# A change to a kernel

A Trainium2 kernel in raw Bass. Each change is traced through the code before it is run; then its result is given, and at the end why.

## The inputs

From the reference program:

~~~python
D_MODEL = 1024
BATCH = 1
SEQ = 512
DEPTH = 1
DEC_BATCH = 8
DEC_SEQ = 8
PAST_LEN = 4096
PAGE_SIZE = 128
MIX_WIDTH = D_MODEL
SB_HEAD_DIM = 64
SB_WIDTH = MIX_WIDTH // 2
SB_HEADS = SB_WIDTH // SB_HEAD_DIM
SB_SCALE = SB_HEAD_DIM ** -0.5
SB_BIAS_INIT = -7.0
CONV_CH = MIX_WIDTH - SB_WIDTH
CONV_GROUP_DIM = 64
CONV_GROUPS = CONV_CH // CONV_GROUP_DIM
CONV_K = 3
IN_WIDTH = 3 * SB_WIDTH + 3 * CONV_CH
N_MEM = 256
CA_HEADS = 4
CA_HEAD_DIM = 128
CA_WIDTH = CA_HEADS * CA_HEAD_DIM
CA_SCALE = CA_HEAD_DIM ** -0.5
D_FF = ((8 * D_MODEL // 3 + 255) // 256) * 256
BLOCK_Q = 128
EPS = 1e-6
kernel_name = "hymba_stickbreak_shortconv_decode_step"
~~~

The reference program's inputs, by name, type and shape:

~~~text
x_prompt: float32 [1, 512, 1024]
x_sample: float32 [8, 8, 1024]
mem_prompt: float32 [1, 256, 1024]
cache_sb_k: float32 [1, 320, 128, 8, 64]
cache_sb_v: float32 [1, 320, 128, 8, 64]
cache_mem_k: float32 [1, 8, 256, 4, 128]
cache_mem_v: float32 [1, 8, 256, 4, 128]
state_conv: float32 [1, 8, 2, 512]
page_table: int32 [8, 32]
g_mix: float32 [1, 1024]
w_in: float32 [1, 1024, 3072]
sb_bias: float32 [1, 8]
w_conv: float32 [1, 3, 512]
g_attn_out: float32 [1, 512]
g_conv_out: float32 [1, 512]
w_out: float32 [1, 1024, 1024]
g_mem: float32 [1, 1024]
g_ca: float32 [1, 1024]
w_cq: float32 [1, 1024, 512]
w_ck: float32 [1, 1024, 512]
w_cv: float32 [1, 1024, 512]
w_co: float32 [1, 512, 1024]
g_ffn: float32 [1, 1024]
w_gate: float32 [1, 1024, 2816]
w_up: float32 [1, 1024, 2816]
w_down: float32 [1, 2816, 1024]
g_final: float32 [1024]
~~~

## The kernel

This version passes the check below. Parts that the changes do not touch are left out, as marked.

~~~python
from contextlib import ExitStack
import numpy as np
import concourse.bass as bass
from concourse import mybir
F32 = mybir.dt.float32
F32R = mybir.dt.float32r
I32 = mybir.dt.int32
ALU = mybir.AluOpType
ACT = mybir.ActivationFunctionType
AX = mybir.AxisListType
P = 128
D = 1024
KD = D // P
SEQ = 512
# ... lines 15 to 17 left out
T = SEQ + NS
HALF = T // 2
HEADS, HD = 8, 64
HP = HEADS * HD // P
CH = 512
KC = CH // P
PAGES = 32
NMEM = 256
MT = NMEM // P
CAH = 4
# ... lines 28 to 32 left out
SLOTW = 256
# ... lines 34 to 36 left out
def hybrid_layer(nc, x_p, x_s, mem, ck, cv, cmk, cmv, st_conv, ptab, g_mix, w_in, sb_bias, w_conv,
# ... lines 38 to 41 left out
    with ctx:
# ... lines 43 to 51 left out
        def at(name, shape, off, dt=F32):
            return nc.alloc_sbuf_tensor_at(name, [P] + shape, dt, offset=off)
        def sem(name):
            return ctx.enter_context(nc.semaphore(name))
        R_X, R_H, R_P = region(KD * T * 4), region(2 * KD * T * 4), region(24 * T * 4)
        R_W, R_M, R_K = region(6 * 8192), region(16384), region(8192)
        R_V, R_C, R_R = region(14336), region(4096), region(2304 + 1024 + 1024 + 320)
# ... lines 59 to 61 left out
        pT = at("pT", [24, T], R_P)
        w_raw = [at(f"w_raw{i}", [8, SLOTW], R_W + i * 8192) for i in range(2)]
        w_hi = [at(f"w_hi{i}", [8, SLOTW], R_W + (4 - 2 * i) * 8192, F32R) for i in range(2)]
# ... lines 65 to 68 left out
        cs = at("cs", [KC, 18], R_R + 4352)
        x_sq = at("x_sq", [D], R_P)
        x_dg = at("x_dg", [5, P], R_P + 4096)
        x_tok = at("x_tok", [5, D], R_P + 18432)
        mT = at("mT", [KD, NMEM], R_K)
        m_dg = at("m_dg", [MT, P], R_P + 6656)
        m_tok = at("m_tok", [MT, D], R_V)
        st_rows = at("st_rows", [CH], R_V + 8192)
        vec_rows = at("vec_rows", [P], R_V + 10240)
        m_hi = at("m_hi", [KD, NMEM], R_M, F32R)
        m_lo = at("m_lo", [KD, NMEM], R_M + 8192, F32R)
        mkT = at("mkT", [CAH, NMEM], R_K)
        mv_tok = at("mv_tok", [MT, CH], R_K + 4096)
        v_tok = at("v_tok", [5, CH], R_V)
        mvT = at("mvT", [CAH, NMEM], R_V + 10240)
# ... lines 84 to 90 stand in the diff
        beta = at("beta", [2, SEQ], R_P + T_B * T * 4)
        om = at("om", [2, SEQ], R_P + T_B * T * 4 + 4096)
        aw = at("aw", [2, SEQ], R_P + T_U * T * 4)
        awT = at("awT", [2, 4, P], R_P + T_U * T * 4 + 4096)
        run = at("run", [2, SEQ + 1], R_M)
        q_fix = at("q_fix", [SEQ], R_M + 4224)
        k_fix = at("k_fix", [SEQ], R_M + 6272)
        v_fix = at("v_fix", [4, P], R_M + 8320)
        q_bd = at("q_bd", [2, HP, 32], R_M + 10368)
        beta_s = at("beta_s", [SEQ], R_M + 11392)
        om_s = at("om_s", [SEQ], R_M + 13440)
        aw_s = at("aw_s", [SEQ], R_H + 32768)
        awT_s = at("awT_s", [4, P], R_H + 34816)
        zeros = at("zeros", [32], region(128))
        run_s = at("run_s", [SEQ + 1], region(2080))
# ... lines 106 to 108 left out
        kT = at("kT", [2, HP, SEQ], R_W + 32768)
        sq_a = at("sq_a", [KC, T], R_P)
        caq = at("caq", [CAH, T], R_P)
        caoT = at("caoT", [CAH, T], R_P + CAH * T * 4)
        R_CA = R_P + 2 * CAH * T * 4
        prob = at("prob", [2, 4, NMEM], R_CA)
        probT = at("probT", [2, MT, SEQ], R_CA + 8192)
# ... lines 116 to 119 left out
        mem_off = [R_M + i * 4096 for i in range(4)] + [R_V + i * 4096 for i in range(3)] + \
# ... lines 121 to 125 left out
        f_hi = at("f_hi", [12, T], R_P, F32R)
        f_lo = at("f_lo", [12, T], R_P + 12 * T * 4, F32R)
# ... lines 128 to 131 left out
        y_rows = at("y_rows", [5, D], R_P)
# ... lines 133 to 141 left out
        stT = at("stT", [KC, 2 * BS], R_C + 3520)
# ... lines 143 to 150 left out
        def tiled(ap, f=P):
            return ap.rearrange("p (a f) -> p a f", f=f)
        def kview(w):
            return w[0].rearrange("(k p) n -> p k n", p=P)
        views = {"inb": kview(w_in)[:, :, T_B * P:], "in": kview(w_in), "ck": kview(w_ck), "cv": kview(w_cv), "out": kview(w_out),
                 "cq": kview(w_cq), "co": kview(w_co), "gate": kview(w_gate), "up": kview(w_up),
                 "down": kview(w_down)}
        STAGES = [("inb", 8, 3), ("in", 8, 3), ("ck", 8, 1), ("cv", 8, 1), ("out", 8, 2), ("cq", 8, 1), ("co", 4, 2),
                  ("gu0", 8, 6), ("down0", 6, 4), ("gu1", 8, 5), ("down1", 5, 4)]
        FF0 = (0, 12)
        NAMES = [name for name, _, _ in STAGES]
        KN = {name: kn for name, kn, _ in STAGES}
        PAIRS = {name: pairs for name, _, pairs in STAGES}
        SLOT0 = {name: sum(2 * p for _, _, p in STAGES[:i]) for i, name in enumerate(NAMES)}
        s_id, s_x = sem("identity_loaded"), [sem(f"x_loaded{i}") for i in range(3)]
        s_const, s_m, s_pt = sem("consts_loaded"), sem("mem_loaded"), sem("ptab_loaded")
        s_set = sem("ones_and_token_set")
        s_tr, s_ev = sem("unit_transposed"), [sem("bank4_copied"), sem("bank5_copied")]
# ... lines 169 to 175 stand in the diff
        s_hi = {n: sem(f"operand_hi_{n}") for n in ("inb", "ck", "out", "cq", "co", "gu0")}
        NORMS = ["inb", "ck", "att", "conv", "cq", "gu0", "fin"]
        s_acc = {n: sem(f"square_added_{n}") for n in ("out", "co", "down1")}
        s_sq = {n: sem(f"squares_{n}") for n in NORMS}
        s_sum = {n: sem(f"sums_{n}") for n in NORMS}
        s_ms = {n: sem(f"meansq_{n}") for n in NORMS}
        s_rt = {n: sem(f"root_{n}") for n in NORMS}
        s_evac = {n: sem(f"evacuated_{n}") for n in NAMES}
        s_dve = sem("vector_step")
        s_out, s_kv_out = sem("outputs_stored"), sem("kv_rows_stored")
        s_conv, s_cs = sem("conv_done"), sem("conv_rows_staged")
        s_sig = sem("sigmoid_done")
        s_h, s_hid = sem("hidden_step"), sem("hidden_ready")
        s_y, s_sq_early, s_mix = sem("y_rstd"), sem("early_squares"), sem("mixer_scaled")
        p_ = {n: sem(f"prompt_{n}") for n in ("qk_fixed", "bias_fixed", "v_fixed", "score", "beta", "om", "scan", "weight", "tr",
                                              "copied_a", "copied_d", "out", "out_copied")}
        m_ = {n: sem(f"sample_{n}") for n in ("queries", "k_copied_a", "k_copied_d", "score", "beta",
                                              "om", "run", "weight", "tr", "tr_copied", "pv",
                                              "rows", "rows_tr", "rows_copied")}
        s_kp = [sem("k_pages0"), sem("k_pages1")]
        s_vp = [sem("v_pages0"), sem("v_pages1")]
        s_ktr = sem("k_page_transposed")
        c_ = {n: sem(f"cross_{n}") for n in ("score", "max", "exp", "prob", "tr", "tr_copied", "out", "out_copied",
                                             "queries", "zeroed", "rows", "rows_tr")}
        s_cmk, s_cmv = sem("mem_k_loaded"), [sem("mem_v_loaded0"), sem("mem_v_loaded1")]
        steps, grants = [0], [0]
        def step(dve, ins):
            steps[0] += 1
            ins.then_inc(s_dve, 1)
            dve.wait_ge(s_dve, steps[0])
        def grant(semaphore, n):
            grants[0] += 1
            nc.vector.memset(token[0:1, grants[0]:grants[0] + 1], 0.0).then_inc(semaphore, n)
        units = []
        def batch(pairs_):
            a = len(units)
            units.extend(pairs_)
            return range(a, len(units))
        def rows_of(m):
            return P if m < NB else NS
        def to_tokens(src, k0, m, dst):
            r = rows_of(m)
            return [src[:, k0 + j, m * P:m * P + r] for j in range(4)], tiled(dst[0:r, :])
        U_X = batch([([x_tok[0:rows_of(m), m, (4 * kh + j) * P:(4 * kh + j + 1) * P] for j in range(4)],
                      xT[:, 4 * kh:4 * kh + 4, m * P:m * P + rows_of(m)]) for m in range(5) for kh in range(2)])
        U_VEC = batch([([vec_rows[0:NVEC, :]], cvec[:, :].rearrange("p (a f) -> p a f", a=1)),
                       ([st_rows[0:2 * BS, j * P:(j + 1) * P] for j in range(4)], stT[:, :, :])])
        U_M = batch([([m_tok[:, m, (4 * kh + j) * P:(4 * kh + j + 1) * P] for j in range(4)],
# ... lines 224 to 231 stand in the diff
        U_Y = batch([to_tokens(yT, 4 * kh, m, y_rows[:, m, kh * 512:(kh + 1) * 512])
                     for m in range(5) for kh in range(2)])
        def copied(eng, u):
            eng.wait_ge(s_ev[0], u // 2 + 1)
            eng.wait_ge(s_ev[1], (u + 1) // 2)
        def tr_pe(pe, us):
            for u in us:
                srcs, _ = units[u]
                if u >= 2:
                    pe.wait_ge(s_ev[u % 2], u // 2)
                for j, src in enumerate(srcs):
                    p_in, f = src.shape[0], src.shape[-1]
                    op = nc.tensor.transpose(ps[0:f, 4 + u % 2, j * P:j * P + p_in], src, ident[0:p_in, 0:p_in])
                op.then_inc(s_tr, 1)
        def tr_copy(eng, us, scale=None):
            for u in us:
                srcs, dst = units[u]
                p_in, f = srcs[0].shape[0], srcs[0].shape[-1]
                eng.wait_ge(s_tr, u + 1)
                bank = tiled(ps[0:f, 4 + u % 2, 0:len(srcs) * P])[:, :, 0:p_in]
                c = scale(u) if scale else None
                if eng is nc.vector:
                    op = nc.vector.tensor_copy(dst, bank) if c is None else \
                        nc.vector.tensor_scalar(dst, bank, c, None, ALU.mult)
                else:
                    op = nc.scalar.activation(dst, bank, ACT.Copy, scale=1.0 if c is None else c)
                op.then_inc(s_ev[u % 2], 1)
        def even(us):
            return [u for u in us if u % 2 == 0]
        def odd(us):
            return [u for u in us if u % 2]
        def rms_sum(dve, name, buf, kt):
            dve.wait_ge(s_sq[name], 1)
            while kt > 2:
                kt //= 2
                step(dve, nc.vector.tensor_tensor(buf[:, 0:kt, :], buf[:, 0:kt, :], buf[:, kt:2 * kt, :], ALU.add))
            nc.vector.tensor_tensor(buf[:, 0, :], buf[:, 0, :], buf[:, 1, :], ALU.add).then_inc(s_sum[name], 1)
        def rms_pe(pe, name, total, n, after=None):
            if after:
                pe.wait_ge(s_rt[after], 1)
# ... lines 272 to 277 left out
        def rms_root(act, name, dst, n, feats):
            nc.scalar.preload_act_table(ACT.Sqrt)
            act.wait_ge(s_ms[name], 1)
            nc.scalar.activation(halves(dst), ps[:, 6:8, 0:n // 2], ACT.Sqrt,
                                 bias=cst[:, 0:1], scale=1.0 / feats).then_inc(s_rt[name], 1)
        def rms_inv(dve, name, buf):
            dve.wait_ge(s_rt[name], 1)
            step(dve, nc.vector.reciprocal(buf, buf))
        def hi_parts(act, name, src, g0, tiles, dst0=0):
            for k in tiles:
                scale = 1.0 if g0 is None else cvec[:, g0 + k:g0 + k + 1]
                hi = m_hi if name == "ck" else h_hi
                nc.scalar.activation(hi[:, dst0 + k, :], src[:, k, :], ACT.Copy, scale=scale).then_inc(s_hi[name], 1)
        def lo_parts(dve, name, src, g0, tiles, dst0=0, done=0):
            hi, lo = (m_hi, m_lo) if name == "ck" else (h_hi, h_lo)
            for n, k in enumerate(tiles):
                dve.wait_ge(s_hi[name], done + n + 1)
                h = hi[:, dst0 + k, :].bitcast(F32)
                if g0 is None:
                    op = nc.vector.tensor_tensor(lo[:, dst0 + k, :], src[:, k, :], h, ALU.subtract)
                else:
                    op = nc.vector.scalar_tensor_tensor(out=lo[:, dst0 + k, :], in0=src[:, k, :],
# ... lines 300 to 302 left out
        def load_stage(sp, name, grants=()):
            n0, kn = SLOT0[name], KN[name]
            def body(i):
                for s in range(2):
                    sp.wait_ge(s_wlo, i * 2 + (n0 + s - 1))
                    if name[:2] == "gu":
                        src = views["gate" if s == 0 else "up"][:, :, bass.ds(i * SLOTW + FF0[int(name[2])] * P, SLOTW)]
                    elif name[:4] == "down":
                        k0 = FF0[int(name[4])] + s * kn
                        src = views["down"][:, k0:k0 + kn, bass.ds(i * SLOTW, SLOTW)]
                    else:
                        src = views[name][:, :, bass.ds(i * (2 * SLOTW) + s * SLOTW, SLOTW)]
                    sp.dma_start(w_raw[s][:, 0:kn, :], src).then_inc(s_full[s], 16)
            if n0 == 0:
                with sp.Fori(1, PAIRS[name]) as i:
                    body(i)
            else:
                with sp.Fori(0, PAIRS[name]) as i:
                    body(i)
        def split_hi(act, name, i, s):
            act.wait_ge(s_full[s], i * 16 + (SLOT0[name] * 8 + 16))
            nc.scalar.activation(w_hi[s][:, 0:KN[name], :], w_raw[s][:, 0:KN[name], :], ACT.Copy).then_inc(s_whi, 1)
        def split_stage(act, name, more=None, between=None, after=None, first=True):
            prev = NAMES[NAMES.index(name) - 1] if name != "inb" else None
            for s in range(2 if first else 0):
                if prev:
                    act.wait_ge(s_tile[prev], 4 * PAIRS[prev] - 2 + 2 * s)
                split_hi(act, name, 0, s)
                if s == 0 and between:
                    between()
            if after:
                after()
            if more:
                more(0)
            if PAIRS[name] > 1:
                with act.Fori(1, PAIRS[name]) as i:
                    for s in range(2):
                        act.wait_ge(s_tile[name], i * 4 + (2 * s - 2))
                        split_hi(act, name, i, s)
                    if more:
                        more(i)
# ... lines 344 to 360 stand in the diff
            kn, down = KN[name], name[:4] == "down"
            parts = [(a, min(a + HALF, n)) for a in range(0, n, HALF)]
            def products(s, t, ks, begin, end, k0=0):
                for k in ks:
                    for w, (weights, x) in enumerate(((w_hi, hi), (w_hi, lo), (w_lo, hi))):
                        for hf, (a, b) in enumerate(parts):
# ... lines 367 to 371 left out
            def slot(i, s, gu=None):
                pe.wait_ge(s_wlo, i * 2 + (SLOT0[name] + s + 1))
                for t in range(2):
                    if gu:
                        pe.wait_ge(s_free[gu], 4 * PAIRS[gu] + 1 + t)
                    elif not down:
                        pe.wait_ge(s_free[name], i * 4 + (2 * s + t + 1))
                    elif s == 0:
                        pe.wait_ge(s_free[name], i * 2 + (t + 1))
# ... lines 381 to 393 stand in the diff
                    hook()
                products(0, 1, range(kn), True, True).then_inc(s_tile[name], 1)
                slot(0, 1)
                if PAIRS[name] > 1:
                    with pe.Fori(1, PAIRS[name]) as i:
                        for s in range(2):
                            slot(i, s)
            elif down:
                gu = "gu" + name[4]
                pe.wait_ge(s_h, 8 * PAIRS["gu0"] * int(name[4]) + 24)
# ... lines 404 to 406 left out
                with pe.Fori(1, PAIRS[name]) as i:
                    for s in range(2):
                        slot(i, s)
            else:
                with pe.Fori(0, PAIRS[name]) as i:
                    for s in range(2):
                        slot(i, s)
        def gemm_out(pe):
            def products(s, t, conv, ks):
                for k in ks:
                    for w, (weights, x) in enumerate(((w_hi, h_hi), (w_hi, h_lo), (w_lo, h_hi))):
                        for hf in range(2):
                            op = nc.tensor.matmul(ps[:, (0 if conv else 4) + 2 * t + hf, 0:HALF],
                                                  weights[s][:, k + (KC if conv else 0), t * P:(t + 1) * P],
                                                  x[:, k + (0 if conv else KC), hf * HALF:(hf + 1) * HALF],
                                                  start=k == 0 and w == 0, stop=k == KC - 1 and w == 2)
                return op
            def slot(i, s):
                pe.wait_ge(s_wlo, i * 2 + (SLOT0["out"] + s + 1))
                for t in range(2):
# ... lines 427 to 433 stand in the diff
            rms_pe(pe, "att", sq_a[:, 0, :], T, "conv")
            products(0, 1, True, range(KC))
            pe.wait_ge(s_wlo, SLOT0["out"] + 1)
            for k in range(KC):
                pe.wait_ge(s_op["out"], KC + k + 1)
                op = products(0, 0, False, [k])
            op.then_inc(s_tile["out"], 1)
            pe.wait_ge(s_rt["att"], 1)
            products(0, 1, False, range(KC)).then_inc(s_tile["out"], 1)
            slot(0, 1)
            with pe.Fori(1, PAIRS["out"]) as i:
# ... lines 445 to 458 left out
        def pair(t):
            return ps[:, 2 * t:2 * t + 2, 0:HALF]
        def tile_of(dst, i):
            return dst[:, bass.ds(i, 1), :].rearrange("p o (a b) -> p (o a) b", a=2)
        def evac_scaled(dve, name, dst, scale):
            with dve.Fori(0, PAIRS[name]) as i:
                for j in range(4):
# ... lines 466 to 476 stand in the diff
            if total is not None:
                step(dve, nc.vector.memset(total[:, :], 0.0))
            def tile(i, j, last=False):
                dve.wait_ge(s_tile[name], i * 4 + (j + 3 if down else j + 1))
                x = tile_of(xT, i * n + j)
                if name == "out":
# ... lines 483 to 500 left out
            with dve.Fori(0, PAIRS[name] - peeled) as i:
                for j in range(n):
                    tile(i, j)
            for j in range(n if peeled else 0):
                tile(PAIRS[name] - 1, j, j == n - 1)
# ... lines 506 to 517 left out
        def cross_act(act):
            nc.scalar.preload_act_table(ACT.Exp)
            cross_exp(act, 0)
            tr_copy(act, even(U_SMK[0]))
            for u in range(UNITS):
                act.wait_ge(c_["tr"], u + 1)
                if u < CAH:
                    nc.scalar.activation(probT[:, u % 2, :, :], ps[:, 2 * (u % 2):2 * (u % 2) + 2, :], ACT.Copy)\
                        .then_inc(c_["tr_copied"], 1)
                else:
                    act.wait_ge(c_["zeroed"], u - CAH + 1)
                    for m in range(MT):
                        src = ps[:, 2 * (u % 2) + m, 0:P].rearrange("p (h b t) -> p b h t", h=CAH, b=4)
                        dst = own(u)[:, :, m, :].rearrange("p b (h n) -> p b h n", h=CAH)
# ... lines 532 to 542 left out
                if u < CAH:
                    dst, src = caoT[:, u, 0:SEQ], ps[:, 6 + u % 2, :]
                else:
                    nc.scalar.activation(ca_rows[:, :], ps[:, 6 + u % 2, 0:P], ACT.Copy).then_inc(c_["rows"], 1)
                    act.wait_ge(c_["rows_tr"], u - CAH + 1)
                    dst = caoT[:, :, SEQ + 32 * (u - CAH):SEQ + 32 * (u - CAH) + 32]
                    src = tiled(ps[:, 6 + u % 2, P:2 * P], 32)
                nc.scalar.activation(dst, src, ACT.Copy).then_inc(c_["out_copied"], 1)
# ... lines 551 to 627 left out
        def cross_pe(pe):
            pe.wait_ge(s_evac["cq"], 1)
# ... lines 630 to 666 left out
        def _(sp):
# ... lines 668 to 672 left out
            sp.dma_start(w_raw[0][:, :, :], views["inb"][:, :, 0:SLOTW]).then_inc(s_full[0], 16)
# ... lines 674 to 681 left out
            sp.dma_start(w_raw[1][:, :, :], views["inb"][:, :, SLOTW:2 * SLOTW]).then_inc(s_full[1], 16)
            sp.dma_start(m_tok[:, :, :], mem[0].rearrange("(m p) n -> p m n", p=P)).then_inc(s_m, 16)
            sp.dma_start(ptb[0:1, :], ptab.rearrange("(o b) n -> o (b n)", o=1)).then_inc(s_pt, 16)
            for name in ("inb", "in", "ck", "cv"):
                load_stage(sp, name)
            sp.wait_ge(s_pt, 16)
            with sp.Fori(0, GROUPS) as g:
                for c in range(CP):
                    load_pages(sp, g, c, ck, k_page, s_kp, s_ktr, 8)
            sp.wait_ge(m_["pv"], 8 * GROUPS + 1)
            load_stage(sp, "out")
            def load_mem(src, b, place):
                return sp.dma_start(place[:, :, :], src[0, b].rearrange("(m p) h d -> p m (h d)", p=P))
# ... lines 695 to 708 left out
        def _(pool):
            for name in ("inb", "in", "ck", "cv"):
                lo_stage(pool, name)
            pool.wait_ge(s_pt, 16)
            with pool.Fori(0, GROUPS) as g:
                for c in range(CP):
                    load_pages(pool, g, c, cv, v_page, s_vp, m_["pv"], 1)
            for name in NAMES[NAMES.index("out"):]:
                lo_stage(pool, name)
        @block.scalar
# ... lines 719 to 725 stand in the diff
            split_hi(act, "inb", 0, 1)
            for m in range(5):
                act.wait_ge(s_x[m // 2], 16)
                nc.scalar.activation(x_sq[0:rows_of(m), :], x_tok[0:rows_of(m), m, :], ACT.Square,
                                     accum_out=x_ss[0:rows_of(m), m:m + 1]).then_inc(s_sq["inb"], 1)
                act.wait_ge(s_sq["inb"], m + 1)
            nc.scalar.preload_act_table(ACT.Sqrt)
            act.wait_ge(s_ms["inb"], 1)
            nc.scalar.activation(rstd[:, 0:SEQ], ps[:, 6, 0:SEQ], ACT.Sqrt, bias=cst[:, 0:1], scale=1.0 / D)
            nc.scalar.activation(rstd[:, SEQ:T], ps[:, 7, 0:NS], ACT.Sqrt, bias=cst[:, 0:1], scale=1.0 / D)\
                .then_inc(s_rt["inb"], 1)
            act.wait_ge(s_m, 16)
            for m in range(MT):
                if m:
                    act.wait_ge(s_sq["ck"], m)
                nc.scalar.activation(x_sq[:, :], m_tok[:, m, :], ACT.Square,
                                     accum_out=x_ss[:, 5 + m:6 + m]).then_inc(s_sq["ck"], 1)
            with act.Fori(1, PAIRS["inb"]) as i:
                for s in range(2):
                    act.wait_ge(s_tile["inb"], i * 4 + (2 * s - 2))
                    split_hi(act, "inb", i, s)
            def before_in():
                tr_copy(act, even(U_M))
            def bias_and_memory():
                act.wait_ge(s_bmm, 1)
                nc.scalar.activation(bias_p[:, 0, :], ps[:, 6, 0:HEADS], ACT.Copy).then_inc(s_bc, 1)
                nc.scalar.activation(bias_p[:, 1, :], ps[:, 6, 0:HEADS], ACT.Copy, scale=-1.0).then_inc(s_bc, 1)
                nc.scalar.activation(bias_s[:, 0:1], ps[:, 7, 0:1], ACT.Copy).then_inc(s_bc, 1)
                nc.scalar.activation(bias_s[:, 1:2], ps[:, 7, 0:1], ACT.Copy, scale=-1.0).then_inc(s_bc, 1)
                nc.scalar.activation(rstd_m[:, :], ps[:, 7, P:P + NMEM], ACT.Sqrt, bias=cst[:, 0:1], scale=1.0 / D)\
                    .then_inc(s_rt["ck"], 1)
                copied(act, U_M[-1])
                hi_parts(act, "ck", mT, G_MEM, range(KD))
            def norm_conv():
                rms_root(act, "conv", rstd_c[:, :], T, CH)
            def kv_rows():
                tr_copy(act, even(U_VT))
                tr_copy(act, even(U_KT))
                copied(act, U_KT[-1])
                for src, dst_p, dst_s in ((v_tok, out_v_p, out_v_s), (k_rows, out_k_p, out_k_s)):
                    act.dma_start(dst_p[0, 0].rearrange("(m p) h d -> p m (h d)", p=P), src[:, 0:NB, :])\
                        .then_inc(s_kv_out, 16)
                    act.dma_start(dst_s[0].rearrange("b t h d -> (b t) (h d)"), src[0:NS, NB, :])\
# ... lines 769 to 778 stand in the diff
            for src, dst in ((mk_rows, out_mk), (mv_tok, out_mv)):
                act.dma_start(dst[0, 0].rearrange("(m p) h d -> p m (h d)", p=P), src[:, :, :]).then_inc(s_out, 16)
            def copy_k(g, c):
                for q in range(0, 8, 2):
                    if q == 0:
                        act.wait_ge(m_["score"], g * 9 + (c + 1))
                    act.wait_ge(s_ktr, g * 64 + (8 * c + q + 17))
                    nc.scalar.activation(kT[:, q // 4, :, (q % 4) * P:(q % 4 + 1) * P], tiled(ps[:, q % 3, :]),
                                         ACT.Copy).then_inc(m_["k_copied_a"], 1)
# ... lines 788 to 794 left out
            def copy_weights(S, new):
                act.wait_ge(m_["tr"], S + 2)
                if new:
                    nc.scalar.activation(awT_s[:, 0, :], ps[:, 4, 0:P], ACT.Copy).then_inc(m_["tr_copied"], 1)
                else:
                    nc.scalar.activation(awT_s[:, :, :], tiled(ps[:, 4, :]), ACT.Copy).then_inc(m_["tr_copied"], 1)
# ... lines 801 to 810 left out
            def prompt_out(g, qb):
                act.wait_ge(p_["out"], g * 4 + (qb + 2))
                act.wait_ge(s_bc, 4)
                nc.scalar.activation(pT[:, bass.ds(g + T_A, 1), qb * P:(qb + 1) * P].rearrange("p o n -> p (o n)"),
                                     ps[:, 4, 0:P], ACT.Copy).then_inc(p_["out_copied"], 1)
            def fix_prompt(g, c):
# ... lines 817 to 819 left out
                nc.scalar.activation(q_fix[:, :], pT[:, bass.ds(g + (T_Q + G), 1), 0:SEQ].rearrange("p o n -> p (o n)"),
                                     ACT.Copy).then_inc(p_["qk_fixed"], 1)
                nc.scalar.activation(k_fix[:, :], pT[:, bass.ds(g + (T_K + G), 1), 0:SEQ].rearrange("p o n -> p (o n)"),
                                     ACT.Copy).then_inc(p_["qk_fixed"], 1)
                nc.scalar.activation(bias_fix[:, :, :], bias_p[:, :, bass.ds(g * 2 + 2 * G, 2)], ACT.Copy)\
                    .then_inc(p_["bias_fixed"], 1)
                act.wait_ge(p_["bias_fixed"], g + (G + 1))
            def group(g, last):
                for c in range(8):
                    sample_sigmoids(g * 9 + (c + 1), SEQ)
# ... lines 830 to 835 left out
                        prompt_sigmoids(g, c // 2)
                    else:
                        act.wait_ge(p_["tr"], g * 4 + (c // 2 + 2))
                        nc.scalar.activation(awT[:, 0, 0:c // 2 + 1, :], tiled(ps[:, 5, 0:(c // 2 + 1) * P]), ACT.Copy)\
                            .then_inc(p_["copied_a"], 1)
                if not last:
                    sample_sigmoids(g * 9 + 9, NS)
# ... lines 843 to 852 stand in the diff
                if not last:
                    copy_weights(g * 9 + 9, True)
            fix_prompt(0, 0)
            sample_sigmoids(0, NS)
            copy_k(0, 0)
            copy_weights(0, True)
            act.wait_ge(s_out, 16 * 4)
            with act.Fori(0, GROUPS - 1) as g:
# ... lines 861 to 864 left out
            hi_parts(act, "out", pT[:, T_A:T_A + KC, :], G_ATT, range(KC), KC)
            nc.scalar.activation(sq_a[:, 3, 0:SEQ], pT[:, T_A + 3, 0:SEQ], ACT.Square)
            nc.scalar.activation(sq_a[:, :, SEQ:T], pT[:, T_A:T_A + KC, SEQ:T], ACT.Square).then_inc(s_sq["att"], 1)
            act.wait_ge(m_["pv"], 8 * GROUPS + 2)
            split_hi(act, "out", 0, 1)
            rms_root(act, "att", rstd[:, :], T, CH)
            split_stage(act, "out", first=False)
            def operand(name, g0, prev):
                def run_():
                    act.wait_ge(s_tile[prev], 4 * PAIRS[prev])
# ... lines 875 to 878 left out
            split_stage(act, "cq", between=operand("cq", G_CA, "out"),
# ... lines 880 to 885 left out
            split_stage(act, "co", first=False)
# ... lines 887 to 890 left out
                        nc.scalar.activation(sbuf_[:, t, :], gbuf[:, t, :], ACT.Sigmoid).then_inc(s_sig, 1)
                return more
            def after_gu0():
                rms_root(act, "gu0", rstd[:, :], T, D)
                nc.scalar.preload_act_table(ACT.Sigmoid)
            split_stage(act, "gu0", sigmoid_of("gu0"), between=operand("gu0", G_FFN, "co"), after=after_gu0)
# ... lines 897 to 902 stand in the diff
            act.wait_ge(s_y, 1)
            for m in range(5):
                tr_copy(act, even(U_Y[2 * m:2 * m + 2]), lambda u: y_r[0:rows_of((u - U_Y[0]) // 2), (u - U_Y[0]) // 2:(u - U_Y[0]) // 2 + 1])
                copied(act, U_Y[2 * m + 1])
                if m < NB:
                    act.dma_start(y_p[0, m * P:(m + 1) * P, :], y_rows[:, m, :]).then_inc(s_out, 16)
            act.dma_start(y_s.rearrange("b t n -> (b t) n"), y_rows[0:NS, NB, :]).then_inc(s_out, 16)
        @block.vector
        def _(dve):
            nc.vector.memset(ones[:, :], 1.0).then_inc(s_set, 1)
            nc.vector.memset(cst[:, :], EPS).then_inc(s_set, 1)
            grant(s_free["inb"], 2)
            dve.wait_ge(s_id, 16)
            tr_copy(dve, odd(U_X))
            copied(dve, U_VEC[-1])
            lo_parts(dve, "inb", xT, G_MIX, range(KD))
            nc.vector.tensor_scalar(bias_dg[0:HEADS, :], ident[0:HEADS, 0:HEADS], bias_col[0:HEADS, 0:1], None,
                                    ALU.mult).then_inc(s_set, 1)
            for m in range(5):
                dve.wait_ge(s_sq["inb"], m + 1)
                op = nc.vector.tensor_scalar(x_dg[0:rows_of(m), m, :], ident[0:rows_of(m), :],
                                             x_ss[0:rows_of(m), m:m + 1], None, ALU.mult)
            op.then_inc(s_sum["inb"], 1)
            rms_inv(dve, "inb", rstd[:, :])
            for m in range(MT):
                dve.wait_ge(s_sq["ck"], m + 1)
                op = nc.vector.tensor_scalar(m_dg[:, m, :], ident, x_ss[:, 5 + m:6 + m], None, ALU.mult)
            op.then_inc(s_sum["ck"], 1)
            evac_scaled(dve, "inb", pT[:, T_B:, :], rstd[:, :])
            tr_copy(dve, odd(U_M))
            grant(s_free["in"], 2)
            step(dve, nc.vector.memset(c_sum[:, :], 0.0))
            def convolve(k):
                w = [cvec[:, W_CONV + 4 * j + k:W_CONV + 4 * j + k + 1] for j in range(3)]
                u, y = pT[:, T_U + k, :], pT[:, T_C + k, :]
                us, ys = (a[:, SEQ:T].rearrange("p (b t) -> p b t", t=TS) for a in (u, y))
                st = stT[:, k, :].rearrange("p (b j) -> p b j", j=2)
                def add(dst, src, wj):
                    step(dve, nc.vector.scalar_tensor_tensor(out=dst, in0=src, scalar=wj, in1=dst,
                                                             op0=ALU.mult, op1=ALU.add))
                step(dve, nc.vector.tensor_tensor(u, y, u, ALU.mult))
                step(dve, nc.vector.tensor_scalar(y, u, w[2], None, ALU.mult))
                add(y[:, 1:SEQ], u[:, 0:SEQ - 1], w[1])
                add(y[:, 2:SEQ], u[:, 0:SEQ - 2], w[0])
# ... lines 947 to 950 left out
                nc.vector.tensor_copy(cs[:, k, 0:2], u[:, SEQ - 2:SEQ])
                nc.vector.tensor_copy(cs[:, k, 2:18].rearrange("p (b j) -> p b j", j=2), us[:, :, TS - 2:TS])
            def convolve_end(k):
                y = pT[:, T_C + k, :]
                step(dve, nc.vector.tensor_tensor(y, y, pT[:, T_B + k, :], ALU.mult))
                step(dve, nc.vector.tensor_tensor(c_sq[:, :], y, y, ALU.mult))
                step(dve, nc.vector.tensor_tensor(c_sum[:, :], c_sum[:, :], c_sq[:, :], ALU.add))
            for j in range(4 * PAIRS["in"]):
                dve.wait_ge(s_tile["in"], j + 1)
                step(dve, nc.vector.tensor_tensor(halves(pT[:, j, :]), pair(j % 2), halves(rstd[:, :]), ALU.mult))
                grant(s_free["in"], 1)
                if j < 2 * KC:
                    (convolve if j % 2 == 0 else convolve_end)(j // 2)
                elif j == 2 * KC:
                    grant(s_sum["conv"], 1)
                    lo_parts(dve, "ck", mT, G_MEM, range(KD))
            grant(s_evac["in"], 1)
            rms_inv(dve, "ck", rstd_m[:, :])
            grant(s_free["ck"], 2)
# ... lines 970 to 993 stand in the diff
            for name, n in (("score", 1), ("weight", 2), ("tr", 1), ("out", 1), ("out_copied", 1)):
                grant(p_[name], n)
            for name, n in (("k_copied_a", 4), ("k_copied_d", 4), ("weight", 1),
                            ("tr", 1), ("tr_copied", 1), ("rows", 1), ("rows_copied", 1)):
                grant(m_[name], n)
            def copy_k(g, c):
                for q in range(1, 8, 2):
# ... lines 1001 to 1003 left out
                    nc.vector.tensor_copy(kT[:, q // 4, :, (q % 4) * P:(q % 4 + 1) * P], tiled(ps[:, q % 3, :]))\
                        .then_inc(m_["k_copied_d"], 1)
            def weights(S, R, w):
                dve.wait_ge(m_["om"], S + 1)
                if w == NS:
                    nc.vector.memset(run_s[:, w:w + 1], 1.0).then_inc(m_["run"], 1)
                    dve.wait_ge(m_["run"], R + 1)
                    R = R + 1
                nc.vector.tensor_tensor_scan(run_s[:, 0:w][:, ::-1], om_s[:, 0:w][:, ::-1], om_s[:, 0:w][:, ::-1],
                                             run_s[:, w:w + 1], ALU.mult, ALU.bypass).then_inc(m_["run"], 1)
                dve.wait_ge(m_["run"], R + 1)
                dve.wait_ge(m_["tr"], S + 1)
                nc.vector.tensor_tensor(aw_s[:, 0:w], beta_s[:, 0:w], run_s[:, 1:w + 1], ALU.mult)\
                    .then_inc(m_["weight"], 1)
                dve.wait_ge(m_["weight"], S + 2)
                nc.vector.tensor_copy(run_s[:, SEQ:SEQ + 1], run_s[:, 0:1]).then_inc(m_["run"], 1)
                dve.wait_ge(m_["run"], R + 2)
            def prompt_weights(g, qb):
                nk = (qb + 1) * P
                for h2 in range(2):
                    dve.wait_ge(p_["om"], g * 8 + (2 * qb + h2 + 1))
                    nc.vector.tensor_tensor_scan(run[:, h2, 0:nk][:, ::-1], om[:, h2, 0:nk][:, ::-1],
# ... lines 1026 to 1030 left out
                    nc.vector.tensor_tensor(aw[:, h2, 0:nk], beta[:, h2, 0:nk], run[:, h2, 1:nk + 1], ALU.mult)\
                        .then_inc(p_["weight"], 1)
            def queries(g, c):
                G = c // 8
                for s in range(2):
                    for h2 in range(2):
                        op = nc.vector.tensor_copy(
                            q_bd[64 * h2:64 * h2 + 64, s, :, 16 * s + 8 * h2:16 * s + 8 * h2 + 8],
                            pT[64 * h2:64 * h2 + 64, T_Q:T_Q + HP, bass.ds(g * 16 + (SEQ + 8 * s + 16 * G), 8)])
# ... lines 1040 to 1045 left out
            def group(g, last):
# ... lines 1047 to 1062 left out
                nc.vector.tensor_copy(o_pair[:, :, :], tiled(ps[:, 6, 0:2 * P])).then_inc(m_["rows"], 1)
# ... lines 1064 to 1092 left out
            def operand_lo(name, g0, prev):
                def run_():
                    dve.wait_ge(s_free[prev], 4 * PAIRS[prev] + 2)
# ... lines 1096 to 1103 left out
            dve.wait_ge(s_evac["cq"], 1)
# ... lines 1105 to 1112 left out
            for half in range(2):
                hidden_dve(dve, half)
                name = f"down{half}"
                grant(s_free[name], 2)
                if half == 0:
                    evac_residual(dve, name)
                    grant(s_free["gu1"], 2)
                else:
                    evac_residual(dve, name, gbuf[:, 0, :], gbuf[:, 1, :], yT)
            grant(s_sum["fin"], 1)
            grant(s_evac["down1"], 1)
            dve.wait_ge(s_rt["fin"], 1)
            step(dve, nc.vector.reciprocal(y_r[:, :], y_r[:, :]))
            grant(s_y, 1)
            for m in range(5):
                tr_copy(dve, odd(U_Y[2 * m:2 * m + 2]), lambda u: y_r[0:rows_of((u - U_Y[0]) // 2), (u - U_Y[0]) // 2:(u - U_Y[0]) // 2 + 1])
        @block.tensor
        def _(pe):
            pe.wait_ge(s_id, 16)
            for m in range(5):
                pe.wait_ge(s_x[m // 2], 16)
                tr_pe(pe, U_X[2 * m:2 * m + 2])
            pe.wait_ge(s_set, 1)
            pe.wait_ge(s_const, 16 * 11)
            tr_pe(pe, U_VEC)
            def bias_and_memory():
                pe.wait_ge(s_m, 16)
                tr_pe(pe, U_M)
                pe.wait_ge(s_set, 3)
                pe.wait_ge(s_rt["inb"], 1)
# ... lines 1143 to 1145 left out
                pe.wait_ge(s_sum["ck"], 1)
# ... lines 1147 to 1150 left out
            def x_rms():
                pe.wait_ge(s_sum["inb"], 1)
# ... lines 1153 to 1156 left out
                op.then_inc(s_ms["inb"], 1)
            gemm(pe, "inb", h_hi, h_lo, peel=True, hook=x_rms)
            bias_and_memory()
            gemm(pe, "in", h_hi, h_lo)
            rms_pe(pe, "conv", c_sum, T, "ck")
            pe.wait_ge(s_evac["in"], 1)
            tr_pe(pe, U_VT)
# ... lines 1164 to 1173 stand in the diff
                for h2 in range(2):
                    r = slice(64 * h2, 64 * h2 + 64)
                    nc.tensor.matmul(ps[:, 5 + 2 * h2, 0:(qb + 1) * P], q_fix[r, qb * P:(qb + 1) * P],
                                     k_fix[r, 0:(qb + 1) * P], start=True, stop=False)
                for h2 in range(2):
                    op = nc.tensor.matmul(ps[:, 5 + 2 * h2, qb * P:(qb + 1) * P], ident, cc[:, C_CMASK:C_CMASK + P],
                                          start=False, stop=True)
# ... lines 1181 to 1209 left out
            def new_scores(g, c):
# ... lines 1211 to 1214 left out
                for s in range(2):
                    for j in range(HP):
                        op = nc.tensor.matmul(ps[32 * j:32 * j + 32, 3, 0:NS], q_bd[:, s, j, :],
                                              pT[:, T_K + j, SEQ:T], start=False, stop=s == 1)
# ... lines 1219 to 1236 left out
            def new_transposes(g, c):
# ... lines 1238 to 1241 left out
                nc.tensor.transpose(ps[:, 4, 0:P], aw_s[:, 0:P], ident).then_inc(m_["tr"], 1)
# ... lines 1243 to 1346 left out
~~~

## The check

Each version is built for the chip and then run in the instruction-level simulator with its race detector on. The run must end, and the outputs must be finite and agree with the reference within bounds. A version can fail by a data race, a semaphore race, a deadlock, NaN or inf, wrong values, a read of memory that it has not written, or a refusal by the build. The simulator fills memory that was never written with NaN and refuses most reads of bytes that still belong to an earlier tile.

## Change 1, to the kernel above

~~~diff
--- before.py
+++ after.py
@@ -84,7 +84,7 @@
         k_rows = at("k_rows", [5, CH], R_H + 16384)
         c_sum = at("c_sum", [T], R_V)
         c_sq = at("c_sq", [T], R_V + 2304)
-        rstd_c = at("rstd_c", [T], R_V + 10240)
+        rstd_c = at("rstd_c", [T], R_P + 12 * T * 4 + 6656)
         T_Q, T_K, T_A, T_B, T_C, T_U = 0, 4, 8, 12, 16, 20
         mk_rows = at("mk_rows", [MT, CH], R_P + T_B * T * 4)
         cs_rows = at("cs_rows", [CH], R_P + T_B * T * 4 + 4096)
@@ -169,7 +169,7 @@
         s_bmm, s_bc = sem("bias_product"), sem("bias_copied")
         s_full = [sem("weights_loaded0"), sem("weights_loaded1")]
         s_whi, s_wlo = sem("weights_hi"), sem("weights_lo")
-        s_half_hi, s_half_lo = sem("out_half_slot_hi"), sem("out_half_slot_lo")
+        s_half_hi, s_half_lo = sem("half_slot_hi"), sem("half_slot_lo")
         s_tile = {n: sem(f"tile_{n}") for n in NAMES}
         s_free = {n: sem(f"banks_{n}") for n in NAMES}
         s_op = {n: sem(f"operand_{n}") for n in ("inb", "ck", "out", "cq", "co", "gu0")}
@@ -224,8 +224,7 @@
                       mT[:, 4 * kh:4 * kh + 4, m * P:(m + 1) * P]) for m in range(MT) for kh in range(2)])
         U_VT = batch([to_tokens(pT, T_A, m, v_tok[:, m, :]) for m in range(5)])
         U_KT = batch([to_tokens(pT, T_K, m, k_rows[:, m, :]) for m in range(5)])
-        U_CS = batch([([cs[:, j, :] for j in range(4)], tiled(cs_rows[0:18, :]))])
-        U_MK = batch([([src[:, j, m * P:(m + 1) * P] for j in range(4)], tiled(dst[:, m, :]))
+        U_MK = batch([([cs[:, j, :] for j in range(4)], tiled(cs_rows[0:18, :]))] + [([src[:, j, m * P:(m + 1) * P] for j in range(4)], tiled(dst[:, m, :]))
                       for src, dst in ((mkT, mk_rows), (mvT, mv_tok)) for m in range(MT)])
         U_SMK = [batch([([smk_tok[b][:, m, j * P:(j + 1) * P] for j in range(4)], smkT[:, b, :, m * P:(m + 1) * P])
                         for b in (2 * i, 2 * i + 1) for m in range(MT)]) for i in range(4)]
@@ -344,17 +343,24 @@
         def split_lo(s, ks):
             return nc.gpsimd.tensor_tensor(w_lo[s][:, ks, :], w_raw[s][:, ks, :], w_hi[s][:, ks, :].bitcast(F32),
                                            ALU.subtract)
+        def split_hi_halves(act, name, first, second):
+            act.wait_ge(s_full[0], SLOT0[name] * 8 + 16)
+            nc.scalar.activation(w_hi[0][:, first, :], w_raw[0][:, first, :], ACT.Copy).then_inc(s_half_hi, 1)
+            nc.scalar.activation(w_hi[0][:, second, :], w_raw[0][:, second, :], ACT.Copy).then_inc(s_whi, 1)
+        LOW, HIGH = slice(0, KC), slice(KC, 2 * KC)
         def lo_stage(pool, name):
             def body(i, s):
                 pool.wait_ge(s_whi, i * 2 + (SLOT0[name] + s + 1))
                 split_lo(s, slice(0, KN[name])).then_inc(s_wlo, 1)
-            if name == "out":
-                pool.wait_ge(s_half_hi, 1)
-                split_lo(0, slice(KC, 2 * KC)).then_inc(s_half_lo, 1)
+            halved = name in ("inb", "out")
+            if halved:
+                n = ("inb", "out").index(name) + 1
+                pool.wait_ge(s_half_hi, n)
+                split_lo(0, LOW if n == 1 else HIGH).then_inc(s_half_lo, 1)
                 pool.wait_ge(s_whi, SLOT0[name] + 1)
-                split_lo(0, slice(0, KC)).then_inc(s_wlo, 1)
+                split_lo(0, HIGH if n == 1 else LOW).then_inc(s_wlo, 1)
                 body(0, 1)
-            with pool.Fori(1 if name == "out" else 0, PAIRS[name]) as i:
+            with pool.Fori(1 if halved else 0, PAIRS[name]) as i:
                 for s in range(2):
                     body(i, s)
         def gemm(pe, name, hi, lo, n=T, peel=False, hook=None, prev=None):
@@ -381,13 +387,18 @@
                     products(s, t, range(kn), not down or s == 0, not down or s == 1, s * kn if down else 0)\
                         .then_inc(s_tile[name], 1)
             if peel:
-                pe.wait_ge(s_wlo, SLOT0[name] + 1)
+                if name == "inb":
+                    pe.wait_ge(s_half_lo, 1)
+                else:
+                    pe.wait_ge(s_wlo, SLOT0[name] + 1)
                 if prev:
                     pe.wait_ge(s_free[prev], 4 * PAIRS[prev] + 2)
                 else:
                     pe.wait_ge(s_free[name], 2)
                 for k in range(kn):
                     pe.wait_ge(s_op[name], k + 1)
+                    if name == "inb" and k == KC:
+                        pe.wait_ge(s_wlo, 1)
                     op = products(0, 0, [k], k == 0, k == kn - 1)
                 op.then_inc(s_tile[name], 1)
                 if hook:
@@ -427,7 +438,7 @@
                     pe.wait_ge(s_free["out"], i * 4 + (2 * s + t + 1))
                     products(s, t, True, range(KC))
                     products(s, t, False, range(KC)).then_inc(s_tile["out"], 1)
-            pe.wait_ge(s_half_lo, 1)
+            pe.wait_ge(s_half_lo, 2)
             for k in range(KC):
                 pe.wait_ge(s_op["out"], k + 1)
                 products(0, 0, True, [k])
@@ -466,11 +477,12 @@
                     dve.wait_ge(s_tile[name], i * 4 + (j + 1))
                     nc.vector.tensor_tensor(tile_of(dst, i * 4 + j), pair(j % 2), halves(scale), ALU.mult)\
                         .then_inc(s_free[name], 1)
-        def evac_mem(dve, name, dst):
+        def evac_mem(dve, name, dst, between):
             for j in range(4):
                 dve.wait_ge(s_tile[name], j + 1)
                 nc.vector.tensor_tensor(dst[:, j, :], ps[:, 2 * (j % 2), 0:NMEM], rstd_m[:, :], ALU.mult)\
                     .then_inc(s_free[name], 1)
+                between(j)
         def evac_residual(dve, name, total=None, square=None, scaled=None, before_last_sum=None):
             down = name[:4] == "down"
             n = 2 if down else 4
@@ -719,7 +731,7 @@
         def _(act):
             act.wait_ge(s_set, 2)
             tr_copy(act, even(U_X))
-            split_hi(act, "inb", 0, 0)
+            split_hi_halves(act, "inb", LOW, HIGH)
             tr_copy(act, U_VEC)
             copied(act, U_VEC[-1])
             hi_parts(act, "inb", xT, G_MIX, range(KD))
@@ -769,10 +781,9 @@
                         .then_inc(s_kv_out, 16)
             split_stage(act, "in", between=before_in, after=bias_and_memory)
             split_stage(act, "ck", between=norm_conv, after=kv_rows)
-            split_stage(act, "cv")
+            split_stage(act, "cv", between=lambda: tr_copy(act, even(U_MK[0:3])))
             nc.scalar.preload_act_table(ACT.Sigmoid)
-            tr_copy(act, even(U_CS))
-            tr_copy(act, even(U_MK))
+            tr_copy(act, even(U_MK[3:5]))
             copied(act, U_MK[-1])
             act.dma_start(out_c_p[0, 0], cs_rows[0:2, :]).then_inc(s_out, 16)
             act.dma_start(out_c_s[0].rearrange("b k n -> (b k) n"), cs_rows[2:18, :]).then_inc(s_out, 16)
@@ -843,10 +854,7 @@
                     fix_prompt(g, 8)
                 else:
                     hi_parts(act, "out", pT[:, T_C:T_C + KC, :], None, range(KC))
-                    act.wait_ge(s_full[0], SLOT0["out"] * 8 + 16)
-                    nc.scalar.activation(w_hi[0][:, KC:2 * KC, :], w_raw[0][:, KC:2 * KC, :], ACT.Copy)\
-                        .then_inc(s_half_hi, 1)
-                    nc.scalar.activation(w_hi[0][:, 0:KC, :], w_raw[0][:, 0:KC, :], ACT.Copy).then_inc(s_whi, 1)
+                    split_hi_halves(act, "out", HIGH, LOW)
                     nc.scalar.activation(sq_a[:, 0:3, 0:SEQ], pT[:, T_A:T_A + 3, 0:SEQ], ACT.Square)\
                         .then_inc(s_sq_early, 1)
                 prompt_out(g, 3)
@@ -897,6 +905,7 @@
             split_stage(act, "down0")
             split_stage(act, "gu1", sigmoid_of("gu1"))
             split_stage(act, "down1")
+            nc.scalar.preload_act_table(ACT.Sqrt)
             act.wait_ge(s_ms["fin"], 1)
             nc.scalar.activation(y_r[:, :], ps[:, 6, 0:5], ACT.Sqrt, bias=cst[:, 0:1], scale=1.0 / D)\
                 .then_inc(s_rt["fin"], 1)
@@ -970,24 +979,29 @@
             grant(s_ktr, 8)
             tr_copy(dve, odd(U_VT))
             tr_copy(dve, odd(U_KT))
-            rms_inv(dve, "conv", rstd_c[:, :])
-            for k in range(KC):
+            nc.vector.memset(zeros[:, :], 0.0)
+            nc.vector.memset(aw_s[:, :], 0.0)
+            def inverse(j):
+                if j % 2:
+                    half = rstd_c[:, (j // 2) * HALF:(j // 2 + 1) * HALF]
+                    step(dve, nc.vector.reciprocal(half, half))
+            def norm(k):
                 y = pT[:, T_C + k, :]
                 step(dve, nc.vector.scalar_tensor_tensor(out=y, in0=y, scalar=cvec[:, G_CONV + k:G_CONV + k + 1],
                                                          in1=rstd_c[:, :], op0=ALU.mult, op1=ALU.mult))
-            evac_mem(dve, "ck", mkT)
+            dve.wait_ge(s_rt["conv"], 1)
+            evac_mem(dve, "ck", mkT, inverse)
+            grant(s_evac["ck"], 1)
             grant(s_free["cv"], 2)
-            evac_mem(dve, "cv", mvT)
+            tr_copy(dve, odd(U_MK[0:3]))
+            evac_mem(dve, "cv", mvT, norm)
             grant(s_evac["cv"], 1)
             grant(m_["pv"], 2)
             dve.wait_ge(s_kv_out, 16 * 4)
             grant(s_ktr, 8)
-            tr_copy(dve, odd(U_CS))
-            tr_copy(dve, odd(U_MK))
+            tr_copy(dve, odd(U_MK[3:5]))
             dve.wait_ge(s_tile["cv"], 4)
-            nc.vector.memset(run[:, :, :], 1.0)
-            nc.vector.memset(zeros[:, :], 0.0)
-            nc.vector.memset(aw_s[:, :], 0.0)
+            nc.vector.memset(run[:, :, P:SEQ + 1:P], 1.0)
             step(dve, nc.vector.memset(q_bd[:, :, :, :], 0.0))
             copied(dve, U_MK[-1])
             nc.vector.memset(v_tok[NS:P, NB, :], 0.0)
@@ -1164,10 +1178,11 @@
             tr_pe(pe, U_KT)
             pe.wait_ge(s_op["ck"], KD)
             gemm(pe, "ck", m_hi, m_lo, NMEM)
+            pe.wait_ge(s_evac["ck"], 1)
+            tr_pe(pe, U_MK[0:3])
             gemm(pe, "cv", m_hi, m_lo, NMEM)
             pe.wait_ge(s_evac["cv"], 1)
-            tr_pe(pe, U_CS)
-            tr_pe(pe, U_MK)
+            tr_pe(pe, U_MK[3:5])
             def prompt_scores(g, qb):
                 if qb == 0:
                     pe.wait_ge(p_["qk_fixed"], g * 2 + 2)
~~~

### Trace

1. The hunks in order.
 - `rstd_c` moves from `R_V + 10240` to `R_P + 12 * T * 4 + 6656`.
 - `s_half_hi` and `s_half_lo` get new names.
 - `U_CS` becomes the first unit of `U_MK`.
 - `split_hi_halves`, `LOW`, `HIGH` are new; `lo_stage` halves slot 0 for "inb" and "out".
 - The peeled `gemm` waits on `s_half_lo` for "inb", then on `s_wlo` at k == KC; `gemm_out` waits for `s_half_lo` 2.
 - `evac_mem` takes a callback.
 - ACT uses the halves helper twice, copies `U_MK[0:3]` inside "cv" and `U_MK[3:5]` after it, and preloads Sqrt before the final root.
 - DVE moves the memsets of `zeros` and `aw_s`, interleaves inverse and norm with the evacuations, grants `s_evac["ck"]`, and narrows the `run` memset.
 - PE transposes `U_MK[0:3]` between "ck" and "cv".

2. Bytes of `rstd_c`. T is 576, a row 2304 bytes, so T_B covers R_P+27648 to 36864. The new place is 34304 to 36608. `mk_rows` is 27648 to 31744 and `cs_rows` 31744 to 33792, both clear of it. T_C begins at 36864. Does ACT overwrite T_B data still in use? The readers are the `convolve_end` steps at j = 1, 3, 5, 7. `grant(s_sum["conv"], 1)` comes at j = 8, and `rms_root` waits on `s_ms["conv"]`, which follows that sum on PE. The stepped DVE reads are therefore finished. `mvT` at R_V+10240 would have collided with the old place, and no longer does.

3. The far end of that lifetime: `om` occupies 31744 to 35840 and overlaps `rstd_c`. Could a prompt sigmoid write it before `norm(3)` reads? `norm` runs with `step` inside the "cv" evacuation, then `grant(s_evac["cv"], 1)`. PE transposes `U_MK[3:5]` only after that, and ACT passes `copied(act, U_MK[-1])` before its main loop. The overlap is ordered.

4. Weight halves for "inb". SLOT0 is 0. ACT waits `s_full[0]` 16, writes `w_hi[0]` rows 0 to 3 (`s_half_hi` 1), then rows 4 to 7 (`s_whi` 1). Pool waits 1, writes low rows 0 to 3 (`s_half_lo` 1), waits `s_whi` 1, writes rows 4 to 7 (`s_wlo` 1), then `body(0, 1)` waits 2 and gives 2. The loop from i = 1 waits 3 and 4, then at i = 2 waits 5 and 6. Counts match six slots.

5. PE for "inb": k = 0 to 3 read rows covered by `s_half_lo` 1, whose chain includes ACT's first half. At k = 4 = KC it waits `s_wlo` 1, whose chain includes the second. SP refills `w_raw[0]` at i = 1 after `s_wlo` 2 + 0 - 1 = 1, so ACT and Pool have both read the whole slot.

6. "out": n = 2, Pool waits `s_half_hi` 2, and ACT's helper gets HIGH first, as Pool's order does. PE waits `s_half_lo` 2 and its conv products read `k + KC`, the HIGH rows. It waits `SLOT0["out"] + 1` on `s_wlo` before the low rows. The value 1 left by "inb" cannot satisfy a wait for 2.

7. Unit numbers: U_X 0 to 9, U_VEC 10 and 11, U_M 12 to 15, U_VT 16 to 20, U_KT 21 to 25, so `U_MK` is 26 to 30 with 26 the conv rows. Contents and order are unchanged. ACT copies 26 and 28, then 30; DVE copies 27, then 29.

8. Can the early transposes lock up? PE at 26 needs `s_ev[0]` 13 (units 0 to 24), at 27 `s_ev[1]` 13 (1 to 25), at 28 `s_ev[0]` 14, which ACT's copy of 26 gives. ACT reaches it after `split_hi("cv", 0, 0)`, which waits `s_tile["ck"]` 2 and a load gated by `s_wlo` 13. Both slots of "ck" were split before, so "ck" can finish and DVE can grant `s_evac["ck"]`. DVE grants `s_free["cv"]`, then waits `s_tr` 28, which needs nothing later from DVE. Then unit 29 needs `s_ev[1]` 14 (27 copied) and 30 needs `s_ev[0]` 15 (28 copied). Everything advances.

9. PSUM in that stretch: transposes use banks 4 and 5, evacuations of "ck" and "cv" banks 0 and 2. Each copy waits on `s_tr` and each reuse on `s_ev`, so no two engines meet in a bank.

10. Is `mkT` complete when PE reads it? The grant follows four writes and the stepped `inverse(3)` on DVE. The step before the grant waits for the `inverse(3)` that follows those writes on DVE, so they are complete before the grant. `cs` was written far earlier.

11. Inverse: HALF is 288; j = 1 inverts columns 0 to 287, j = 3 inverts 288 to 575, after `dve.wait_ge(s_rt["conv"], 1)`. Every column is inverted once, each with a step, before `norm(0)`. `norm` runs for j = 0 to 3, all KC tiles.

12. Moved `aw_s` memset: R_H+32768 to 34816, inside the former normalised operand area. Is PE still reading it? DVE has passed `tr_copy(dve, odd(U_KT))`, hence `s_tr` 26, and those transposes follow gemm "in". The TensorE page says matmuls complete in program order. `k_rows` ends at R_H+26624, so its outgoing DMA is disjoint. `zeros` has its own region.

13. Narrowed `run`: the slice 128:513:128 sets columns 128, 256, 384, 512. For qb = 0 to 3 the scan writes 0:nk and the product reads 1:nk+1, so the only unwritten column is nk, one of those four. The printed scan is cut off before its initial value; later groups inherit scan-written values at 128 to 384 exactly as a full memset would leave them, so the change makes no difference there. The wait on `s_tile["cv"]` 4 still guards R_M, and the q_bd step publishes it.

14. One extra `grant` takes one more column of `token`. Its width is in left-out lines, so nothing printed shows an overflow. The Sqrt preload precedes a Sqrt activation and follows only Copy work, so no function loses its table.

15. No fault survives. The riskiest new access is ACT's root written into the T_B area and later reused by `om`; the grant of `s_sum["conv"]` closes its start and `s_evac["cv"]` its end. The forecast is that the version passes, with the unseen `token` width and hidden layout as residual risk.

Verdict before the run: it passes the check (chance of passing: 88 in 100).

### Result

The version passed the check.

## Why change 1 passed

A near version read memory that it had not written, or went out of bounds:

~~~text
RuntimeError: Attempt to read data for sbuf tensor rstd_c_80 (id: 38) accessed memory that's potentially conflicting with
  - mvT_76 (line 53, 
~~~

From that version to this one:

~~~diff
--- before.py
+++ after.py
@@ -85,5 +85,5 @@
         c_sum = at("c_sum", [T], R_V)
         c_sq = at("c_sq", [T], R_V + 2304)
-        rstd_c = at("rstd_c", [T], R_V + 10240)
+        rstd_c = at("rstd_c", [T], R_P + 12 * T * 4 + 6656)
         T_Q, T_K, T_A, T_B, T_C, T_U = 0, 4, 8, 12, 16, 20
         mk_rows = at("mk_rows", [MT, CH], R_P + T_B * T * 4)
~~~

The place most easily broken is the lifetime of `rstd_c`. The change passes `norm` to `evac_mem(dve, "cv", mvT, norm)`, so after each tile of `mvT` is written, `norm(j)` still reads all of `rstd_c`. `mvT` spans R_V+10240 to R_V+14336, and its first tile takes R_V+10240 to R_V+11264. At the old offset `rstd_c` would span R_V+10240 to R_V+12544, so the first evacuation would overwrite its head before `norm(0)` reads it.

The near version differs only in that offset. Its message names `rstd_c_80` as the tensor read and `mvT_76` as the conflict. The rule comes from the message and the check: the simulator refuses most reads of bytes now belonging to another tensor. In the kernel before this change, all four norms came before the "ck" and "cv" evacuations, so the shared bytes were safe.

The line `rstd_c = at("rstd_c", [T], R_P + 12 * T * 4 + 6656)` moves it to R_P+34304 through R_P+36608. That clears `mk_rows`, `cs_rows` (which ends at R_P+33792) and T_C, which starts at R_P+36864. The old T_B data there was last read by the stepped `convolve_end` calls, before `grant(s_sum["conv"], 1)`. `om` overlaps the new place, but its sigmoids come after the `s_evac["cv"]` chain.

The trace in hindsight. The forecast was right. Step 2 decided it, naming the `mvT` collision, with step 3 for `om` and step 11 for the norm order. Step 8 says "`split_hi("cv", 0, 0)`, which waits `s_tile["ck"]` 2"; that wait stands in `split_stage`, while `split_hi` waits on `s_full`. The value 2 and the conclusion hold. Step 14 says the Sqrt preload "follows only Copy work"; the sigmoids of `sigmoid_of("gu1")` also precede it, with the "down1" copies between. The unit, semaphore and byte counts recount correctly. Step 2 leaned on left-out lines of `rms_pe`, step 13 on the cut-off scan, step 14 on the unseen `token` width. The pass settles these for the simulator: no out-of-bounds or ordering fault was reported. A run on the chip: not run.

To carry over. When a change interleaves the readers of a scratch buffer with an evacuation that used to follow them, compare the buffer's byte range with that evacuation's destination, then check the last reader of the old data and the first writer of the next at any new place.
